# A change to a kernel

A Trainium2 kernel in Tile for eight cores. Each change is traced through the code before it is run; then its result is given, and at the end why.

## The inputs

From the reference program:

~~~python
D_MODEL = 2048
BATCH = 1
SEQ = 256
DEPTH = 1
GLA_HEADS = 4
GLA_DK = 128
GLA_DV = 256
GLA_RANK = 16
GLA_GATE_TEMP = 16.0
GLA_CHUNK = 64
GLA_K = GLA_HEADS * GLA_DK
GLA_V = GLA_HEADS * GLA_DV
MOBA_HEADS = 8
MOBA_HD = 128
MOBA_W = MOBA_HEADS * MOBA_HD
MOBA_BLOCK = 256
MOBA_TOPK = 3
MOBA_QCHUNK = 32
IN_SIZES = (GLA_K, GLA_K, GLA_V, GLA_V, GLA_RANK, MOBA_W, MOBA_W, MOBA_W, D_MODEL, D_MODEL)
IN_WIDTH = sum(IN_SIZES)
FFN_DIM = 5632
CONV_WIDTH = 3
N_MOD = 6
EPS = 1e-6
kernel_name = "hybrid_gla_moba_convffn_block"
_drawn_inputs = setup_float32
def setup_float32(seed: int = 0) -> dict:
    key = jax.random.key(0)
    ks = jax.random.split(key, 20)
    D, L = D_MODEL, DEPTH
    def w(k, shape, fan_in, s=1.0):
        return jax.random.normal(k, shape, jnp.float32) * (s * fan_in ** -0.5)
    def gain(k, shape):
        return 1.0 + 0.05 * jax.random.normal(k, shape, jnp.float32)
    return {
        "x": jax.random.normal(ks[0], (BATCH, SEQ, D), jnp.float32),
        "c": jax.random.normal(ks[1], (BATCH, D), jnp.float32),
        "w_ada": w(ks[2], (L, D, N_MOD * D), D, 0.5),
        "b_ada": 0.02 * jax.random.normal(ks[3], (L, N_MOD * D), jnp.float32),
        "g_pre_mix": gain(ks[4], (L, D)),
        "w_in": w(ks[5], (L, D, IN_WIDTH), D),
        "w_alpha_up": w(ks[6], (L, GLA_RANK, GLA_K), GLA_RANK),
        "b_alpha": 0.1 * jax.random.normal(ks[7], (L, GLA_K), jnp.float32),
        "g_gla_head": gain(ks[8], (L, GLA_DV)),
        "w_gla_out": w(ks[9], (L, GLA_V, D), GLA_V),
        "w_moba_out": w(ks[10], (L, MOBA_W, D), MOBA_W),
        "w_o": w(ks[11], (L, D, D), D),
        "g_post_mix": gain(ks[12], (L, D)),
        "g_pre_ffn": gain(ks[13], (L, D)),
        "w_up": w(ks[14], (L, D, 2 * FFN_DIM), D),
        "w_conv": w(ks[15], (L, CONV_WIDTH, 2 * FFN_DIM), CONV_WIDTH),
        "b_conv": 0.02 * jax.random.normal(ks[16], (L, 2 * FFN_DIM), jnp.float32),
        "w_down": w(ks[17], (L, FFN_DIM, D), FFN_DIM),
        "g_post_ffn": gain(ks[18], (L, D)),
    }
def setup_float32(seed=0):
    import zlib
    import numpy as np
    out = dict(_drawn_inputs(seed))
    spreads = {}
    factors = {'b_alpha': 4.361,
     'g_gla_head': 4.412,
     'g_post_mix': 3.842,
     'g_pre_ffn': 2.85,
     'b_conv': 7.648,
     'g_post_ffn': 4.078}
    for name, (base, spread) in spreads.items():
        noise = np.random.default_rng([zlib.crc32(name.encode()), seed]).standard_normal(out[name].shape)
        drawn = base * np.exp(spread * noise) if base else spread * noise
        out[name] = __import__('jax').numpy.asarray(drawn.astype(out[name].dtype))
    for name, factor in factors.items():
        out[name] = (out[name] * factor).astype(out[name].dtype)
    return out
def setup_inputs():
    return {k: jnp.asarray(v).astype(jnp.bfloat16) for k, v in setup_float32(0).items()}
~~~

## The kernel

This version passes the check below.

~~~python
from concourse import bass, mybir
from concourse.masks import make_identity
from concourse.replica_groups import get_cc_xor_peer_info
ALL = ("core_a", "core_b", "hbm")
QUAD = ("core_a", "core_b")
G8 = [list(range(8))]
F32 = mybir.dt.float32
BF = mybir.dt.bfloat16
ACT = mybir.ActivationFunctionType
OP = mybir.AluOpType
AX = mybir.AxisListType
ET = mybir.EngineType
D = 2048
T = 256
KT = 16
TOK = 32
HT = 16
TH = 128
EPS = 1e-6
FC = 704
BL = 32
NB = T // BL
CLAMP = 2.0**57
DEPTH = 4
def input_shard_spec():
    return {
        "b_alpha": (None, QUAD),
        "w_alpha_up": (None, None, QUAD),
        "w_gla_out": (None, None, ALL),
        "w_moba_out": (None, None, ALL),
        "w_o": (None, None, ALL),
        "w_down": (None, None, ALL),
    }
def kernel(tc, ins, outs):
    nc = tc.nc
    V, S, P, TE, SY = nc.vector, nc.scalar, nc.gpsimd, nc.tensor, nc.sync
    order_dep = mybir.DependencyInfo(mybir.DependencyClass.NoSync, mybir.DependencyReason.DATA)
    sync_dep = mybir.DependencyInfo(mybir.DependencyClass.Sync, mybir.DependencyReason.DATA)
    with tc.sbuf_pool(name="wt", bufs=1) as wp, tc.sbuf_pool(name="sb", bufs=1) as sp, tc.psum_pool(
        name="ps", bufs=8
    ) as pp, tc.manual_schedule(engines={ET.PE, ET.Activation, ET.DVE, ET.SP}):
        def bank(dt=F32):
            b = pp.tile([128, 512], F32, name="bank", tag="bank", bufs=6)
            return b if dt == F32 else b[:].bitcast(dt)
        def rows16(v):
            return v[:, :].rearrange("o (k p) -> (o k) p", p=128)
        S.preload_act_table_set("natural_log_exp_and_others")
        wo = wp.tile([128, KT, 256], BF, name="wo")
        SY.dma_start(out=wo[:, 0:6], in_=ins["w_o"][0, 0:768, :].rearrange("(k p) c -> p k c", p=128))
        pid = nc.snap(nc.partition_id())
        x_own = sp.tile([128, 2, 256], BF, name="x_own", tag="x_own")
        vec = sp.tile([44, 128], BF, name="vec")
        S.dma_start(out=vec[0:16, :], in_=rows16(ins["c"]))
        S.dma_start(out=vec[16:32, :], in_=rows16(ins["g_pre_mix"]))
        badar = ins["b_ada"][0, :].rearrange("(m r t p) -> m r t p", m=6, r=8, p=128)
        for t in range(2):
            S.dma_start(
                out=vec[32 + 6 * t : 38 + 6 * t, :],
                in_=badar[:, bass.ds(pid, 1), t, :].rearrange("m r p -> m (r p)"),
            )
        wga = sp.tile([128, 2, 16], BF, name="wga")
        S.dma_start(
            out=wga[:],
            in_=ins["w_in"][0, bass.ds(pid * 256, 256), 3072:3088].rearrange("(t p) c -> p t c", p=128),
        )
        h = SY.snap(pid // 2)
        par = nc.snap(pid % 2)
        stream, held, depth = [], [], [DEPTH]
        def load(dst, src):
            i = SY.dma_start(out=dst, in_=src)
            stream.append(i)
            if len(stream) > depth[0]:
                tc.add_manual_dep(i.ins, stream[-1 - depth[0]].ins.name, sync_dep, reason="bounded weight stream")
            while held:
                tc.add_manual_dep(i.ins, held.pop().ins.name, sync_dep, reason="an exchange goes first")
        def load_k(dst, src, piece=4):
            k = dst.shape[1]
            src = src.rearrange("(k p) c -> p k c", p=128)
            for a in range(0, k, piece):
                b = min(k, a + piece)
                load(dst[:, a:b, :], src[:, a:b, :])
        w_ada, w_in, w_up = ins["w_ada"], ins["w_in"], ins["w_up"]
        def ada_block(m, k0=0, t=None, k1=KT):
            t = t or wp.tile([128, KT, 256], BF, name=f"ada{m}", tag="blk", bufs=3)
            load_k(t[:, k0:k1], w_ada[0, k0 * 128 : k1 * 128, bass.ds(pid * 256 + m * D, 256)])
            return t
        ada1 = wp.tile([128, KT, 256], BF, name="ada1", tag="blk", bufs=3)
        load_k(ada1[:, 0:4], w_ada[0, 0:512, bass.ds(pid * 256 + D, 256)])
        SY.dma_start(
            out=x_own[:],
            in_=ins["x"][0, :, :].rearrange("(a r t) (g n) -> r (t g) a n", a=2, t=HT, g=8)[
                bass.ds(pid, 1)
            ].rearrange("r q a n -> q (r a) n"),
        )
        wa = {1: ada_block(1, 4, ada1), 0: ada_block(0)}
        ident = sp.tile([128, 128], BF, name="ident")
        make_identity(nc, ident[:])
        identf = sp.tile([128, 128], F32, name="identf")
        P.tensor_copy(identf[:], ident[:])
        gsum = sp.tile([128, HT, 8], F32, name="gsum")
        P.memset(gsum[:], 1.0 / D)
        P.affine_select(out=gsum[:], in_=gsum[:], compare_op=OP.is_ge, fill=0.0, base=0, pattern=[[-8, HT], [0, 8]], channel_multiplier=1)
        P.affine_select(out=gsum[:], in_=gsum[:], compare_op=OP.is_ge, fill=0.0, base=7, pattern=[[8, HT], [0, 8]], channel_multiplier=-1)
        ones = sp.tile([128, 128], BF, name="ones")
        P.memset(ones[:], 1.0 / 256)
        mneg = sp.tile([128, 128], BF, name="mneg")
        P.memset(mneg[:], 0.0)
        P.affine_select(out=mneg[:], in_=mneg[:], compare_op=OP.is_ge, fill=-1e30, base=0, pattern=[[-1, 128]], channel_multiplier=1)
        mtri = sp.tile([128, 128], F32, name="mtri")
        P.memset(mtri[:], 1.0)
        P.affine_select(out=mtri[:], in_=mtri[:], compare_op=OP.is_ge, fill=0.0, base=0, pattern=[[1, 128]], channel_multiplier=-1)
        zeros = sp.tile([128, T], F32, name="zeros")
        P.memset(zeros[:], 0.0)
        eps = sp.tile([128, 1], F32, name="eps")
        P.memset(eps[:], EPS)
        wgp = sp.tile([128, KT, 32], BF, name="wgp")
        P.memset(wgp[:], 0.0)
        wau4 = sp.tile([128, 128], BF, name="wau4")
        P.memset(wau4[:], 0.0)
        wau = sp.tile([16, 128], BF, name="wau")
        P.dma_start(out=wau[:], in_=ins["w_alpha_up"][0, :, :])
        vec2 = sp.tile([9, 128], BF, name="vec2")
        for i, g in enumerate(("g_post_mix", "g_pre_ffn", "g_post_ffn")):
            P.dma_start(out=vec2[2 * i : 2 * i + 2, :], in_=rows16(ins[g])[bass.ds(pid * 2, 2)])
        P.dma_start(out=vec2[6:8, :], in_=rows16(ins["g_gla_head"]))
        P.dma_start(out=vec2[8:9, :], in_=ins["b_alpha"][:, :])
        cvr = sp.tile([4, 2 * FC], BF, name="cvr")
        for i in range(2):
            P.dma_start(
                out=cvr[0:3, i * FC : (i + 1) * FC], in_=ins["w_conv"][0, :, bass.ds(pid * FC + i * 8 * FC, FC)]
            )
            P.dma_start(
                out=cvr[3:4, i * FC : (i + 1) * FC], in_=ins["b_conv"][:, bass.ds(pid * FC + i * 8 * FC, FC)]
            )
        def warm(n):
            b = bank()
            for _ in range(n):
                TE.matmul(b[:, 0:128], ident[:], ident[:], start=True, stop=True)
        def rstd(sums):
            w = sums.shape[1]
            b = bank()
            TE.matmul(b[:, 0:w], gsum[:].rearrange("p t g -> p (t g)"), sums, start=True, stop=True)
            r = sp.tile([128, 4], F32, name="rstd", tag="rstd", bufs=4)
            S.activation(r[:, 0:w], b[:, 0:w], ACT.Ln, bias=eps[:])
            S.activation(r[:, 2 : 2 + w], r[:, 0:w], ACT.Exp, scale=-0.5)
            return r[:, 2 : 2 + w]
        junk = sp.tile([128, 512], BF, name="junk", tag="junk")
        xs = sp.tile([128, 2], F32, name="xs")
        for a in range(2):
            S.activation(junk[:, a * 256 : (a + 1) * 256], x_own[:, a, :], ACT.Square, accum_out=xs[:, a : a + 1])
        r0 = rstd(xs[:])
        xn = sp.tile([128, 512], BF, name="xn")
        for a in range(2):
            V.tensor_scalar(xn[:, a * 256 : (a + 1) * 256], x_own[:, a, :], r0[:, a : a + 1], None, OP.mult)
        vps = bank(BF)
        TE.transpose(vps[:, 0:44], vec[:, :], ident[0:44, 0:44])
        vt = sp.tile([128, 44], F32, name="vt")
        V.tensor_copy(vt[:], vps[:, 0:44])
        ct = vt[:, 0:16]
        xps = bank(BF)
        for j in range(4):
            TE.transpose(xps[:, j * 128 : (j + 1) * 128], xn[:, j * 128 : (j + 1) * 128], ident[:])
        mine0 = sp.tile([128, 512], BF, name="mine0", tag="mine0")
        xall = sp.tile([128, 8, 512], BF, name="xall", tag="xall")
        for a in range(2):
            for j in range(2):
                V.tensor_tensor(
                    mine0[:].rearrange("p (g j a t) -> p a j g t", g=8, j=2, a=2)[:, a, j],
                    xps[:, (2 * a + j) * 128 : (2 * a + j + 1) * 128].rearrange("p (t g) -> p g t", g=8),
                    vt[:, 16 + j : 32 : 2].unsqueeze(2).to_broadcast([128, 8, HT]),
                    OP.mult,
                )
        ce = sp.tile([128, 16], F32, name="ce")
        S.activation(ce[:], ct, ACT.Exp, scale=-1.0)
        V.tensor_scalar_add(ce[:], ce[:], 1.0)
        V.reciprocal(ce[:], ce[:])
        cs = sp.tile([128, 16], BF, name="cs")
        V.tensor_tensor(cs[:], ct, ce[:], OP.mult)
        last_trigger = {}
        def exchange(dst, src, name, behind=(), after=None, **kw):
            block = nc.cur_bb.bb
            start = len(block.instructions)
            with tc.collective(replica_groups=G8, shared_outs=[dst], sems=1, stream=name) as cc:
                (recv,) = cc.sems
                inc = cc.remote_dma_broadcast_einops(dst, src, remote_sem=recv, **kw)
                made = [i for i in block.instructions[start:] if i.engine == ET.Pool]
                last_trigger[name] = made[-1]
                if after is not None:
                    tc.add_manual_dep(made[-1], after.ins.name, sync_dep, reason="weights go first")
                for other, whole in behind:
                    for i in made if whole else made[-1:]:
                        tc.add_manual_dep(i, last_trigger[other].name, order_dep, reason="order of the exchanges")
                cc.wait_inc(recv, inc, acquire=[dst])
        def gather(dst, src, name, behind=(), after=None):
            exchange(dst, src, name, behind, after, repeat="R p f -> S p R f")
        def scatter(dst, src, name):
            exchange(dst, src, name, rearrange="R p S f -> S p R f")
        modp = sp.tile([128, 44], F32, name="modp")
        def mods_mm(ms):
            b = bank()
            for m in ms:
                for t in range(2):
                    for k in range(KT):
                        TE.matmul(
                            b[:, 2 * m + t : 2 * m + t + 1],
                            wa[m][:, k, t * 128 : (t + 1) * 128],
                            cs[:, k : k + 1],
                            start=(k == 0),
                            stop=(k == KT - 1),
                        )
            return b
        def mods_add(ms, b):
            for m in ms:
                o = 2 * m if m < 2 else 2 * m + 32
                i = V.tensor_tensor(modp[:, o : o + 2], b[:, 2 * m : 2 * m + 2], vt[:, 32 + m : 39 + m : 6], OP.add)
            return i
        first_load = P.tensor_copy(modp[:, 4:36].rearrange("p (t c) -> p t c", t=2), wga[:])
        mb = mods_mm((1, 0))
        warm(28)
        gather(xall[:], mine0[:], "x")
        ready = mods_add((1, 0), mb)
        mall = sp.tile([128, 8, 36], F32, name="mall")
        gather(mall[:], modp[:, 0:36], "m")
        wproj = wp.tile([128, KT, 768], BF, name="wproj", tag="big")
        q4, hs = SY.snap(pid // 4), SY.snap(h % 2)
        c0 = SY.snap(q4 * 256 + hs * 512 + par * (q4 * 256 + 3088 - hs * 256))
        c2 = SY.snap(h * 256 + 2048 + par * (4112 - 2048))
        c3 = SY.snap(h * 256 + 1024 + par * (5136 - 1024))
        held.append(first_load)
        load_k(wproj[:, 0:4, 0:256], w_in[0, 0:512, bass.ds(c0, 256)])
        held.append(ready)
        load_k(wproj[:, 4:, 0:256], w_in[0, 512:, bass.ds(c0, 256)])
        load_k(wproj[:, :, 256:512], w_in[0, :, bass.ds(c2, 256)])
        load_k(wproj[:, :, 512:768], w_in[0, :, bass.ds(c3, 256)])
        wg = []
        for i in range(2):
            t = wp.tile([128, KT, 256], BF, name=f"wg{i}", tag=f"wg{i}")
            load_k(t, w_in[0, :, bass.ds(pid * 256 + 6160 + i * D, 256)])
            wg.append(t)
        wy = wp.tile([128, 2, 8, 256], BF, name="wy", tag="wy")
        load_k(wy[:, 0], ins["w_gla_out"][0, :, :])
        load_k(wy[:, 1], ins["w_moba_out"][0, :, :])
        for j in range(4):
            P.tensor_copy(wau4[32 * j : 32 * j + 16, :], wau[:])
        sc1 = sp.tile([128, KT], F32, name="sc1")
        sh1 = sp.tile([128, KT], F32, name="sh1")
        V.tensor_scalar_add(sc1[:].rearrange("p (c t) -> p c t", t=2), mall[:, :, 2:4], 1.0)
        V.tensor_copy(sh1[:].rearrange("p (c t) -> p c t", t=2), mall[:, :, 0:2])
        hT = sp.tile([128, KT, T], BF, name="hT", tag="hT")
        for k in range(KT):
            src = xall[:, :, k * TOK : (k + 1) * TOK].rearrange("p c (a t) -> p c a t", a=2)
            dst = hT[:, k, :].rearrange("p (a c t) -> p c a t", a=2, c=8)
            if k % 4 in (0, 2) or k == 3:
                V.tensor_scalar(dst, src, sc1[:, k : k + 1], sh1[:, k : k + 1], OP.mult, OP.add)
            elif k % 4 == 1:
                S.activation(dst, src, ACT.Identity, bias=sh1[:, k : k + 1], scale=sc1[:, k : k + 1])
            else:
                P.tensor_scalar(dst, src, sc1[:, k : k + 1], sh1[:, k : k + 1], OP.mult, OP.add)
        P.tensor_copy(
            wgp[:, :, 0:16].rearrange("p (c t) n -> p c t n", c=8), mall[:, :, 4:36].rearrange("p c (t n) -> p c t n", t=2)
        )
        vt2 = sp.tile([128, 9], F32, name="vt2")
        def more_columns():
            v2s = bank(BF)
            TE.transpose(v2s[:, 0:9], vec2[:, :], ident[0:9, 0:9])
            V.tensor_copy(vt2[:], v2s[:, 0:9])
        xc = sp.tile([128, 2, 256], BF, name="xc", tag="x_own")
        P.dma_start(out=xc[:], in_=ins["x"][0, :, bass.ds(pid * 256, 256)].rearrange("(u p) n -> p u n", p=128))
        tiles = [(0, j * 128, 128) for j in range(5)] + [(1, FC + j * 128, 128) for j in range(5)]
        cv = sp.tile([128, 11, 4], F32, name="cv")
        def conv_columns():
            cvb = bank(BF)
            for q in range(10):
                a = tiles[q][1]
                TE.transpose(cvb[:, q * 4 : q * 4 + 4], cvr[:, a : a + 128], ident[0:4, 0:4])
            TE.transpose(cvb[0:64, 40:44], cvr[:, 640:704], ident[0:4, 0:4])
            TE.transpose(cvb[64:128, 40:44], cvr[:, FC + 640 : FC + 704], ident[0:4, 0:4])
            V.tensor_copy(cv[:].rearrange("p a b -> p (a b)"), cvb[:, 0:44])
        def projT(b, w, half=None, start=True, stop=True):
            for k in range(KT):
                if k == KT // 2 and half:
                    half()
                TE.matmul(b, w(k), hT[:, k, :], start=(start and k == 0), stop=(stop and k == KT - 1))
        def col(a):
            return lambda k: wproj[:, k, a * 128 : (a + 1) * 128]
        vsb = sp.tile([128, 2, 256], BF, name="vsb")
        def values_mm(b, tt, k0=0, k1=KT):
            for k in range(k0, k1):
                TE.matmul(
                    b[:, 0:256],
                    hT[:, k, tt * 128 : (tt + 1) * 128],
                    wproj[:, k, 512:768],
                    start=(k == 0),
                    stop=(k == KT - 1),
                )
        sg = sp.tile([128, 2, 512], F32, name="sg")
        def gate_mm():
            for u in range(2):
                for a in range(2):
                    for t in range(2):
                        c = (2 * t + a) * TH
                        for k in range(KT):
                            TE.matmul(
                                gb[u][:, c : c + TH],
                                wg[a][:, k, t * 128 : (t + 1) * 128],
                                hT[:, k, u * TH : (u + 1) * TH],
                                start=(c == 0 and k == 0),
                                stop=(c == 3 * TH and k == KT - 1),
                            )
                            yield
        def fill(work, n=128):
            for _ in range(n):
                if next(work, 0) == 0:
                    break
        def sigmoid(dst, src):
            V.tensor_scalar(dst, src, -40.0, None, OP.max)
            S.activation(dst, dst, ACT.Exp, scale=-1.0)
            S.activation(dst, dst, ACT.Ln, bias=1.0)
            S.activation(dst, dst, ACT.Exp, scale=-1.0)
        mineo = sp.tile([128, 2, 2, TH], BF, name="mineo")
        def t1(name, w=T):
            return sp.tile([128, w], F32, name=name, tag="t1", bufs=8)
        def low_rank():
            gab = bank()
            for k in range(KT):
                j = k % 4
                TE.matmul(
                    gab[32 * j : 32 * j + 32, 0:T],
                    wgp[:, k, :],
                    hT[:, k, :],
                    start=(k < 4),
                    stop=(k >= KT - 4),
                    tile_position=(0, 32 * j),
                )
            gaT = sp.tile([128, T], BF, name="gaT", tag="junk")
            V.tensor_copy(gaT[:], gab[:, 0:T])
            return gaT
        gs = sp.tile([128, 512], F32, name="gs", tag="gs")
        def decay(zb, gr, bqk, qsend, qkp, hp, other):
            zab = t1("zab")
            S.activation(zab[:], zb[:, 0:T], ACT.Abs, bias=vt2[:, 8:9])
            zmn = t1("zmn")
            V.tensor_scalar(zmn[:], zb[:, 0:T], vt2[:, 8:9], 0.0, OP.add, OP.min)
            V.tensor_copy(qsend[:].unsqueeze(1), bqk[:, bass.ds(other, 1)])
            V.tensor_copy(qkp[:, 0:1], bqk[:, bass.ds(hp, 1)])
            S.activation(zab[:], zab[:], ACT.Exp, scale=-1.0)
            S.activation(zab[:], zab[:], ACT.Ln, bias=1.0)
            V.tensor_tensor(zmn[:], zmn[:], zab[:], OP.subtract)
            cb = t1("cb")
            V.tensor_tensor_scan(cb[:], zeros[:], zmn[:], 0.0, OP.add, OP.add)
            cr = sp.tile([128, NB], F32, name="cr")
            V.tensor_scalar(cr[:], cb[:, BL // 2 - 1 : T : BL], 1.0 / 16, None, OP.mult)
            qd = t1("qd")
            V.tensor_tensor(
                qd[:].rearrange("p (i t) -> p i t", i=NB),
                cb[:].rearrange("p (i t) -> p i t", i=NB),
                cb[:, BL // 2 - 1 : T : BL].unsqueeze(2).to_broadcast([128, NB, BL]),
                OP.subtract,
            )
            return cb, cr, qd
        def gla(bq, bk, b2, vb, b4, b5, b6, dec, work):
            cb, cr, qd = dec
            stb = [b4, b5]
            kds = []
            for i in range(NB):
                n = (i + 1) * BL
                kd = sp.tile([128, T], F32, name="kd", tag="kd", bufs=NB)
                S.activation(kd[:, 0:n], cb[:, 0:n], ACT.Exp, bias=cr[:, i : i + 1], scale=-1.0 / 16)
                kds.append(kd)
                if i == 3:
                    S.activation(qd[:], qd[:], ACT.Exp, scale=1.0 / 16)
            gq = t1("gq")
            S.activation(gq[:].unsqueeze(1), qkp[:, bass.ds(hp, 1)], ACT.Copy, scale=128.0**-0.5)
            S.activation(gs[:], gs[:], ACT.Exp, scale=-1.0)
            S.activation(gs[:], gs[:], ACT.Ln, bias=1.0)
            qt = sp.tile([128, T], BF, name="qt")
            V.scalar_tensor_tensor(qt[:], qd[:], CLAMP, gq[:], OP.min, OP.mult)
            gk = t1("gk")
            V.tensor_copy(gk[:].unsqueeze(1), qkp[:, bass.ds(other, 1)])
            values_mm(vb, 0)
            S.copy(vsb[:, 0], vb[:, 0:256])
            S.activation(gs[:], gs[:], ACT.Exp, scale=-1.0)
            gs4 = gs[:].rearrange("p (a u t) -> p u a t", a=2, u=2)
            b24 = b2[:].rearrange("p (a u t) -> p u a t", a=2, u=2)
            vb1 = b6
            ktls = []
            def keys(i):
                n = (i + 1) * BL
                kd = kds[i]
                ktl = sp.tile([128, T], BF, name="ktl", tag="ktl", bufs=6)
                V.scalar_tensor_tensor(ktl[:, 0:n], kd[:, 0:n], CLAMP, gk[:, 0:n], OP.min, OP.mult)
                ktls.append(ktl)
            def scores(i):
                n = (i + 1) * BL
                ktl = ktls[i]
                u = i // 4
                for jt in range(u + 1):
                    m = min(128, n - jt * 128)
                    TE.matmul(
                        stb[u][0:m, jt * 128 + (i % 4) * BL : jt * 128 + (i % 4 + 1) * BL],
                        ktl[:, jt * 128 : jt * 128 + m],
                        qt[:, i * BL : (i + 1) * BL],
                        start=True,
                        stop=True,
                    )
            at = sp.tile([128, 3, 128], BF, name="at")
            def outputs(u):
                ob = vb if u else bq
                for dv in range(2):
                    for jt in range(u + 1):
                        TE.matmul(
                            ob[:, dv * TH : (dv + 1) * TH],
                            vsb[:, jt, dv * 128 : (dv + 1) * 128],
                            at[:, u + jt, :],
                            start=(jt == 0),
                            stop=(jt == u),
                        )
                osq = sp.tile([128, T], BF, name="osq", tag="osq", bufs=2)
                S.activation(osq[:], ob[:, 0:T], ACT.Square)
                gu = gs4[:, u]
                for dv in range(2):
                    V.scalar_tensor_tensor(
                        gu[:, dv], ob[:, dv * TH : (dv + 1) * TH], vt2[:, 6 + dv : 7 + dv], gu[:, dv], OP.mult, OP.mult
                    )
                return osq, gu
            def finish(u, osq, gu):
                rb = stb[u]
                for dv in range(2):
                    TE.matmul(rb[:, 0:TH], ones[:], osq[:, dv * TH : (dv + 1) * TH], start=(dv == 0), stop=(dv == 1))
                rs = t1("rs", TH)
                S.activation(rs[:], rb[:, 0:TH], ACT.Ln, bias=eps[:])
                S.activation(rs[:], rs[:], ACT.Exp, scale=-0.5)
                V.tensor_tensor(mineo[:, u], gu, rs[:].unsqueeze(1).to_broadcast([128, 2, TH]), OP.mult)
            for i in range(5):
                keys(i)
            values_mm(vb1, 1, 0, 2)
            for i in range(4):
                fill(work, i)
                scores(i)
                values_mm(vb1, 1, 2 + i, 3 + i)
            keys(5)
            V.tensor_tensor(at[:, 0], stb[0][:, 0:128], mtri[:], OP.mult)
            V.tensor_tensor(gs4[:, 0], b24[:, 0], gs4[:, 0], OP.mult)
            keys(6)
            scores(4)
            values_mm(vb1, 1, 6, 10)
            o0 = outputs(0)
            scores(5)
            keys(7)
            V.tensor_tensor(gs4[:, 1], b24[:, 1], gs4[:, 1], OP.mult)
            values_mm(vb1, 1, 10, 13)
            scores(6)
            finish(0, *o0)
            values_mm(vb1, 1, 13)
            fill(work, 6)
            scores(7)
            S.copy(vsb[:, 1], vb1[:, 0:256])
            S.copy(at[:, 1], stb[1][:, 0:128])
            V.tensor_tensor(at[:, 2], stb[1][:, 128:256], mtri[:], OP.mult)
            fill(work, 12)
            o1 = outputs(1)
            fill(work, 12)
            finish(1, *o1)
            fill(work, 28)
        def moba(bq, bk, b2, vb, b4, b5, b6, work):
            sc = 128.0**-0.5
            mq = sp.tile([128, 512], BF, name="mq")
            mk = sp.tile([128, 512], BF, name="mk")
            V.tensor_copy(mk[:], b2[:])
            for a, b in enumerate((bq, bk)):
                S.copy(mq[:, a * T : (a + 1) * T], b[:, 0:T])
            pts = sp.tile([128, 3, 2, 128], BF, name="pts")
            pns = []
            values_mm(vb, 0)
            for it in (0, 1):
                n = (it + 1) * 128
                sb = b5 if it else b4
                for a in range(2):
                    TE.matmul(
                        sb[:, a * T : a * T + n],
                        mq[:, a * T + it * 128 : a * T + (it + 1) * 128],
                        mk[:, a * T : a * T + n],
                        start=True,
                        stop=False,
                    )
                    TE.matmul(sb[:, a * T + n - 128 : a * T + n], ident[:], mneg[:], start=False, stop=True)
                st = sp.tile([128, 8], F32, name="st", tag="st", bufs=2)
                s3 = sb[:].rearrange("p (a n) -> p a n", a=2)[:, :, 0:n]
                V.tensor_reduce(st[:, 0:2], s3, AX.X, OP.max)
                V.tensor_scalar(st[:, 2:4], st[:, 0:2], -sc, None, OP.mult)
                ss = sp.tile([128, 2, T], F32, name="ss", tag="kd2", bufs=2)
                for a in range(2):
                    S.activation(
                        ss[:, a, 0:n], s3[:, a], ACT.Exp, bias=st[:, 2 + a : 3 + a], scale=sc, accum_out=st[:, 4 + a : 5 + a]
                    )
                pns.append((it, n, st, ss))
            S.copy(vsb[:, 0], vb[:, 0:256])
            vb1 = b6
            values_mm(vb1, 1)
            for it, n, st, ss in pns:
                V.reciprocal(st[:, 6:8], st[:, 4:6])
                pn = sp.tile([128, 2, T], BF, name="pn", tag="pn", bufs=2)
                V.tensor_tensor(
                    pn[:, :, 0:n], ss[:, :, 0:n], st[:, 6:8].unsqueeze(2).to_broadcast([128, 2, n]), OP.mult
                )
                ptb = (vb if it else bq)[:].bitcast(BF)
                fill(work, 7 * it)
                for jt in range(it + 1):
                    for a in range(2):
                        q = jt * 2 + a
                        TE.transpose(ptb[:, q * 128 : (q + 1) * 128], pn[:, a, jt * 128 : (jt + 1) * 128], ident[:])
                ptf = pts[:].rearrange("p q a i -> p q (a i)")
                if it == 0:
                    V.tensor_copy(ptf[:, 0], ptb[:, 0:256])
                else:
                    for jt in range(2):
                        S.copy(ptf[:, 1 + jt], ptb[:, jt * 256 : (jt + 1) * 256])
                if it == 1:
                    V.tensor_copy(vsb[:, 1], vb1[:, 0:256])
                fill(work, 12)
                mob = b4 if it else b2
                for a in range(2):
                    for jt in range(it + 1):
                        TE.matmul(
                            mob[:, a * TH : (a + 1) * TH],
                            vsb[:, jt, a * 128 : (a + 1) * 128],
                            pts[:, it + jt, a, :],
                            start=(jt == 0),
                            stop=(jt == it),
                        )
                S.copy(mineo[:, it].rearrange("p a t -> p (a t)"), mob[:, 0:T])
            fill(work, 33)
        gb = [pp.tile([128, 512], F32, name=f"gb{a}", tag="gbank", bufs=2) for a in range(2)]
        bq = bank()
        bk = bq[:, T:512]
        projT(bq[:, 0:T], col(0), stop=False)
        gaT = low_rank()
        more_columns()
        zb = bank()
        projT(
            bk, col(1), lambda: TE.matmul(zb[:, 0:T], wau4[:], gaT[:], start=True, stop=True), start=False
        )
        hp = nc.snap((pid // 2) % 2)
        other = nc.snap(1 - hp)
        bqk = bq[:].rearrange("p (a t) -> p a t", a=2)
        qsend = sp.tile([128, T], BF, name="qsend", tag="t1", bufs=8)
        qkp = sp.tile([128, 2, T], BF, name="qkp", tag="gtr")
        b2 = bank()
        dec = decay(zb, b2, bqk, qsend, qkp, hp, other)
        with tc.collective(replica_groups=G8, shared_outs=[qkp[:, 1]], sems=1, stream="qk") as cc:
            (recv,) = cc.sems
            for arm in tc.SwitchCoreId([ET.Pool]):
                peer = get_cc_xor_peer_info(arm.logical, 2, node_id_4=arm.node_id_4)
                cc.remote_dma(
                    qkp[:, 1],
                    qsend[:],
                    remote_sem=recv,
                    pid=peer.peer_pid,
                    routing_id=peer.peer_routing_id,
                    dma_engine_mask=peer.peer_dma_mask,
                )
            cc.wait_inc(recv, 16, acquire=[qkp[:, 1]])
        projT(b2[:, 0:T], col(2), stop=False)
        projT(b2[:, T:512], col(3), start=False)
        vb = gb[1]
        b4, b5, b6 = (bank() for _ in range(3))
        for b, n in ((gb[0], 1), (vb, 1), (b4, 128), (b5, 256), (b6, 1)):
            V.memset(b[:, 0:n], 0.0)
        V.tensor_scalar(gs[:], b2[:], -40.0, None, OP.max)
        with tc.If(par == 0) as which:
            work = gate_mm()
            gla(bq, bk, b2, vb, b4, b5, b6, dec, work)
        with which.Else():
            work = gate_mm()
            moba(bq, bk, b2, vb, b4, b5, b6, work)
        oall2 = sp.tile([128, 2, 8, 2 * TH], BF, name="oall", tag="xall")
        oall = [oall2[:, u] for u in range(2)]
        for u in range(2):
            gather(oall[u], mineo[:, u].rearrange("p a t -> p (a t)"), f"o{u}")
        sigmoid(sg[:, 0, :], gb[0][:])
        wa[2] = ada_block(2)
        load_k(wo[:, 6:], ins["w_o"][0, 768:, :], 5)
        mg = sp.tile([128, 2, 2, TH], BF, name="mg")
        mgall = wp.tile([128, 2, 8, 2 * TH], BF, name="mgall", tag="big")
        sg5 = sg[:].rearrange("p u (t a n) -> p u t a n", t=2, a=2)
        def mix(u):
            ends = []
            for t in range(2):
                b = bank()
                for a in range(2):
                    for i in range(8):
                        TE.matmul(
                            b[:, a * TH : (a + 1) * TH],
                            wy[:, a, i, t * 128 : (t + 1) * 128],
                            oall[u][:, 2 * (i // 2) + a, (i % 2) * TH : (i % 2 + 1) * TH],
                            start=(i == 0),
                            stop=(i == 7),
                        )
                sgt = sg5[:, u, t]
                ends.append(V.tensor_tensor(sgt, b[:, 0 : 2 * TH].rearrange("p (a n) -> p a n", a=2), sgt, OP.mult))
                V.tensor_tensor(mg[:, u, t, :], sgt[:, 0], sgt[:, 1], OP.add)
            gather(mgall[:, u], mg[:, u].rearrange("p t n -> p (t n)"), f"mg{u}")
            held.append(ends[0])
        def spread(colv):
            cw = sp.tile([128, 2, 128], F32, name="cw", tag="junk")
            V.tensor_copy(cw[:], colv.unsqueeze(2).to_broadcast([128, 2, 128]))
            return cw
        def own_row(dst, cw):
            b = bank()
            for j in range(2):
                TE.matmul(b[:, j * 128 : (j + 1) * 128], cw[:, j], identf[:], start=True, stop=True)
            S.copy(dst, b[:, 0:256])
        def square(src, q):
            sqj = sp.tile([128, 256], BF, name="sqj", tag="junk2")
            return S.activation(sqj[:], src, ACT.Square, accum_out=q)
        def gained(src, gain):
            yg = sp.tile([128, 256], F32, name="yg", tag="yg", bufs=2)
            V.tensor_tensor(yg[:], src, gain, OP.mult)
            return yg
        def power(src):
            r = sp.tile([128, 2], F32, name="pw", tag="pw", bufs=4)
            S.activation(r[:, 0:1], src, ACT.Ln, bias=eps[:], scale=1.0 / D)
            S.activation(r[:, 1:2], r[:, 0:1], ACT.Exp, scale=-0.5)
            return r[:, 1:2]
        st = sp.tile([128, 2, 4], F32, name="st1")
        stall = sp.tile([128, 2, 8, 4], F32, name="stall")
        tot = sp.tile([128, 2, 4], F32, name="tot")
        gtr = sp.tile([128, 256], F32, name="gtr", tag="gtr")
        gtc = sp.tile([128, 6], F32, name="gtc")
        x1 = sp.tile([128, 2, 256], F32, name="x1", tag="gs")
        xn2 = sp.tile([128, 2, 256], BF, name="xn2", tag="xn")
        mineh = sp.tile([128, 2, 256], BF, name="mineh", tag="mine0")
        hall = wp.tile([128, 2, 8, 256], BF, name="hall", tag="wg0")
        wup = wp.tile([128, KT, 2 * FC], BF, name="wup")
        for u in range(2):
            square(xc[:, u, :], st[:, u, 3:4])
        def product(u):
            b = bank()
            for k in range(KT):
                TE.matmul(
                    b[:, 0:256],
                    mgall[:, u, k // 2, (k % 2) * TH : (k % 2 + 1) * TH],
                    wo[:, k, :],
                    start=(k == 0),
                    stop=(k == KT - 1),
                )
            return b[:, 0:256]
        def cross(u, yg):
            j2 = sp.tile([128, 256], BF, name="j2", tag="junk3")
            return V.scalar_tensor_tensor(j2[:], yg[:], 2.0, xc[:, u, :], OP.mult, OP.mult, accum_out=st[:, u, 2:3])
        def sums(u):
            V.tensor_reduce(tot[:, u], stall[:, u].rearrange("p c s -> p s c"), AX.X, OP.add)
            return power(tot[:, u, 0:1])
        def second(u, yg, r):
            ms = sp.tile([128, 2], F32, name="ms", tag="ms", bufs=2)
            V.tensor_scalar(ms[:, 0:1], tot[:, u, 1:2], r, tot[:, u, 2:3], OP.mult, OP.add)
            V.tensor_scalar(ms[:, 1:2], ms[:, 0:1], r, tot[:, u, 3:4], OP.mult, OP.add)
            V.tensor_scalar_max(ms[:, 1:2], ms[:, 1:2], 0.0)
            r2 = power(ms[:, 1:2])
            V.scalar_tensor_tensor(x1[:, u, :], yg[:], r, xc[:, u, :], OP.mult, OP.add)
            return r2
        def turned(u):
            hps = [bank(BF)[:, 0:128] for _ in range(2)]
            for j in range(2):
                TE.transpose(hps[j], xn2[:, u, j * 128 : (j + 1) * 128], ident[:])
            return hps
        def hand_out(u, hps):
            V.tensor_scalar(mineh[:, u, 0:128], hps[0], gtc[:, 2:3], gtc[:, 4:5], OP.mult, OP.add)
            S.activation(mineh[:, u, 128:256], hps[1], ACT.Identity, bias=gtc[:, 5:6], scale=gtc[:, 3:4])
            gather(hall[:, u], mineh[:, u], f"h{u}")
        def load_up(a, b, piece, which=(1, 0)):
            for i in which:
                load_k(
                    wup[:, :, i * FC + a : i * FC + b],
                    w_up[0, :, bass.ds(pid * FC + (i * 8 * FC + a), b - a)],
                    piece,
                )
        def mods(m):
            mods_add((m,), mods_mm((m,)))
        fill(work, 4)
        mix(0)
        wa[4] = ada_block(4)
        fill(work)
        sigmoid(sg[:, 1, :], gb[1][:])
        mods(2)
        V.tensor_tensor(gtc[:, 0:2], modp[:, 36:38], vt2[:, 0:2], OP.mult)
        cw = spread(gtc[:, 0:2])
        mix(1)
        wa[3] = ada_block(3, k1=4)
        own_row(gtr[:], cw)
        y0 = product(0)
        early = square(y0, st[:, 0, 0:1])
        yg0 = gained(y0, gtr[:])
        square(yg0[:], st[:, 0, 1:2])
        late = cross(0, yg0)
        gather(stall[:, 0], st[:, 0], "st0")
        held.append(early)
        ada_block(3, 4, wa[3], 8)
        held.append(late)
        ada_block(3, 8, wa[3])
        warm(12)
        conv_columns()
        warm(12)
        y1 = product(1)
        b4, b3 = mods_mm((4,)), mods_mm((3,))
        r2 = second(0, yg0, sums(0))
        yg1 = gained(y1, gtr[:])
        square(y1, st[:, 1, 0:1])
        V.tensor_scalar(xn2[:, 0, :], x1[:, 0, :], r2, None, OP.mult)
        square(yg1[:], st[:, 1, 1:2])
        cross(1, yg1)
        gather(stall[:, 1], st[:, 1], "st1")
        V.scalar_tensor_tensor(gtc[:, 2:4], b4[:, 8:10], 1.0, vt[:, 36:43:6], OP.add, OP.add)
        V.tensor_tensor(gtc[:, 4:6], b3[:, 6:8], vt[:, 35:42:6], OP.add)
        V.tensor_tensor(gtc[:, 2:4], gtc[:, 2:4], vt2[:, 2:4], OP.mult)
        hps = turned(0)
        hand_out(0, hps)
        load_up(384, FC, 3)
        warm(40)
        tiles = [(0, j * 128, 128) for j in range(5)] + [(1, FC + j * 128, 128) for j in range(5)]
        wmix = wp.tile([128, KT, 128], BF, name="wmix")
        def up_mm(dst, q, us, start=False, stop=False, ks=range(KT)):
            for k in ks:
                TE.matmul(
                    dst[:, us.start * TH : us.stop * TH].rearrange("p (u t) -> p u t", t=TH),
                    wmix[:, k, :] if q == 10 else wup[:, k, tiles[q][1] : tiles[q][1] + 128],
                    hall[:, us, k // 2, (k % 2) * TH : (k % 2 + 1) * TH],
                    start=start and k == 0,
                    stop=stop and k == KT - 1,
                )
        up = [pp.tile([128, 512], F32, name=f"up{a}", tag="gbank", bufs=2) for a in range(2)]
        place = {9: up[0][:, 0:T], 8: up[0][:, T:512], 4: up[1][:, 0:T], 3: up[1][:, T:512]}
        halves = slice(0, 1), slice(1, 2)
        r2 = second(1, yg1, sums(1))
        held.append(V.tensor_scalar(xn2[:, 1, :], x1[:, 1, :], r2, None, OP.mult))
        def up_two(a, b, ks):
            for k in ks:
                up_mm(place[a], a, halves[0], start=True, ks=(k,))
                up_mm(place[b], b, halves[0], ks=(k,))
        up_two(9, 8, range(3))
        hps = turned(1)
        hand_out(1, hps)
        up_two(9, 8, range(3, KT))
        S.preload_act_table_set("gelu_apprx_tanh_and_others")
        depth[0] = 6
        load_up(0, 384, 3)
        wa[5] = ada_block(5)
        wd = wp.tile([128, 44, 256], BF, name="wd", tag="big")
        wdr = ins["w_down"][0, :, :].rearrange("(c f) n -> f c n", c=8)
        order = (4, 3, 5, 2, 1, 0)
        for j in order:
            if j == 5:
                for q in range(2):
                    load(wd[64 * q : 64 * q + 64, 40:44, :], wdr[640:704, q:8:2])
                continue
            for c in (0, 4):
                load(wd[:, 8 * j + c : 8 * j + c + 4, :], wdr[j * 128 : (j + 1) * 128, c : c + 4])
        def mixed_tile():
            for a in range(2):
                V.tensor_copy(wmix[:, :, a * 64 : (a + 1) * 64], wup[:, :, a * FC + 640 : (a + 1) * FC])
        def conv(b, q):
            o = t1("cvo")
            S.activation(o[:], b, ACT.Identity, bias=cv[:, q, 3:4], scale=cv[:, q, 2:3])
            for d in (1, 2):
                V.scalar_tensor_tensor(o[:, d:], b[:, 0 : T - d], cv[:, q, 2 - d : 3 - d], o[:, d:], OP.mult, OP.add)
            return o
        act = sp.tile([128, 6, T], BF, name="act")
        acts = {}
        for a, tag in (((4, 3), "wg1"), ((5, 2), "wy"), ((1, 0), "wo")):
            n = 9 if a[0] == 5 else 8
            t = wp.tile([128, n + 8, T], BF, name=f"act{tag}", tag=tag)
            acts[a[0]], acts[a[1]] = t[:, 0:n], t[:, n : n + 8]
        up_two(4, 3, range(9))
        up_mm(place[9], 9, halves[1])
        up_mm(place[8], 8, halves[1], stop=True)
        up_mm(place[4], 4, halves[0], ks=range(9, KT))
        up_mm(place[4], 4, halves[1])
        up_mm(place[3], 3, halves[0], ks=range(9, KT))
        up_mm(place[3], 3, halves[1], stop=True)
        mixed_tile()
        gates = {}
        gates = {}
        def share(j):
            if j == 5:
                S.copy(act[64:128, 5, :], act[0:64, 5, :])
                for q in range(2):
                    p = slice(64 * q, 64 * q + 64)
                    gather(acts[5][p, 1 - q : 9 - q], act[p, 5, :], f"act5{q}")
            elif j < 2:
                gather(acts[j][:, :, 0:TH], act[:, j, 0:TH], f"act{j}")
            else:
                gather(acts[j], act[:, j, :], f"act{j}")
        def gelu(dst, src):
            lastg.append(S.activation(dst, src, ACT.Gelu_apprx_tanh))
        def stages(q, o):
            if q == 10:
                gg = t1("gg")
                def both():
                    gelu(gg[0:64, :], o[64:128, :])
                    V.tensor_tensor(act[0:64, 5, :], o[0:64, :], gg[0:64, :], OP.mult)
                    share(5)
                return both
            if q >= 5:
                gates[q - 5] = gg = t1("gg")
                return lambda: gelu(gg[:], o[:])
            def product():
                V.tensor_tensor(act[:, q, :], o[:], gates[q][:], OP.mult)
                share(q)
            return product
        lastg, behind = [], []
        for q in (9, 8, 4, 3, 10, 7, 6, 5, 2, 1, 0):
            if q not in place:
                place[q] = bank()[:, 0:T]
                up_mm(place[q], q, slice(0, 2), start=True, stop=True)
            rest = stages(q, conv(place[q], q))
            for late in behind:
                late()
            behind = [rest] if q >= 5 else []
            if q < 5:
                rest()
        pre = S.preload_act_table_set("natural_log_exp_and_others")
        tc.add_manual_dep(pre.ins, lastg[-1].ins.name, sync_dep, reason="table after the last gelu")
        fin = sp.tile([128, 2, 256], BF, name="fin")
        oa = sp.tile([128, 2, 8, 256], BF, name="oa", tag="xall")
        gt2r = sp.tile([128, 256], F32, name="gt2r", tag="gtr")
        sd = sp.tile([128, 2], F32, name="sd")
        sdall = sp.tile([128, 2, 8], F32, name="sdall")
        yb = [bank()[:, 0:256] for _ in range(2)]
        def down(j, u, c0=0, c1=8):
            for c in range(c0, c1):
                if j == 5 and c % 2 == 0:
                    continue
                TE.matmul(
                    yb[u],
                    acts[j][:, c, u * TH : (u + 1) * TH],
                    wd[:, 40 + c // 2 if j == 5 else 8 * j + c, :],
                    start=(j == order[0] and c == 0),
                    stop=(j == order[-1] and c == 7),
                )
        for j in (1, 0):
            gather(acts[j][:, :, TH:], act[:, j, TH:], f"act{j}b", [("act0", False)], stream[-4])
        mods(5)
        V.tensor_tensor(gtc[:, 0:2], modp[:, 42:44], vt2[:, 4:6], OP.mult)
        cw = spread(gtc[:, 0:2])
        ygs = {}
        def squares(u):
            square(yb[u], sd[:, u : u + 1])
            gather(sdall[:, u].unsqueeze(2), sd[:, u : u + 1], f"sd{u}", [("act0", True)])
        def rows(u):
            ss = sp.tile([128, 1], F32, name="ss1", tag="ss1", bufs=2)
            V.tensor_reduce(ss[:], sdall[:, u], AX.X, OP.add)
            return power(ss[:])
        def last(u, yg, r):
            return V.scalar_tensor_tensor(fin[:, u, :], yg[:], r, x1[:, u, :], OP.mult, OP.add)
        def spread_out(u, p):
            gather(oa[p : p + 64, u], fin[p : p + 64, u, :], f"out{u}{p}", [("act0", True), ("sd1", False)])
        def store(u, p):
            return SY.dma_start(
                out=outs[0][0, u * TH + p : u * TH + p + 64, :], in_=oa[p : p + 64, u].rearrange("p c n -> p (c n)")
            )
        for j in (4, 3, 5):
            for u in range(2):
                down(j, u)
        own_row(gt2r[:], cw)
        for j, u in ((2, 0), (2, 1), (1, 0), (0, 0)):
            down(j, u)
        squares(0)
        yg0 = gained(yb[0], gt2r[:])
        for j in (1, 0):
            down(j, 1)
        last(0, yg0, rows(0))
        squares(1)
        for p in (0, 64):
            spread_out(0, p)
        store(0, 0)
        yg1 = gained(yb[1], gt2r[:])
        done = last(1, yg1, rows(1))
        for p in (0, 64):
            spread_out(1, p)
        tc.add_manual_dep(store(0, 64).ins, done.ins.name, sync_dep, reason="an exchange goes first")
        for p in (0, 64):
            store(1, p)
~~~

## The check

Each version is built for the chip and then run in the instruction-level simulator with its race detector on. The run must end, and the outputs must be finite and agree with the reference within bounds. A version can fail by a data race, a semaphore race, a deadlock, NaN or inf, wrong values, a read of memory that it has not written, or a refusal by the build. The simulator fills memory that was never written with NaN and refuses most reads of bytes that still belong to an earlier tile. Tile gives a tile its slot at its first write; tiles of one tag take their slots in the order in which the code first writes them, while other ready work may be reordered; a deadlock over slots is found when the kernel is built.

## Change 1, to the kernel above

~~~diff
--- before.py
+++ after.py
@@ -1,6 +1,7 @@
 from concourse import bass, mybir
 from concourse.masks import make_identity
-from concourse.replica_groups import get_cc_xor_peer_info
+from concourse.libnrt import CoreAddress, get_dma_mask_from_physical
+from concourse.replica_groups import get_cc_xor_peer_info, logical_to_physical_core_id
 ALL = ("core_a", "core_b", "hbm")
 QUAD = ("core_a", "core_b")
 G8 = [list(range(8))]
@@ -852,12 +853,30 @@
             return power(ss[:])
         def last(u, yg, r):
             return V.scalar_tensor_tensor(fin[:, u, :], yg[:], r, x1[:, u, :], OP.mult, OP.add)
-        def spread_out(u, p):
-            gather(oa[p : p + 64, u], fin[p : p + 64, u, :], f"out{u}{p}", [("act0", True), ("sd1", False)])
         def store(u, p):
             return SY.dma_start(
                 out=outs[0][0, u * TH + p : u * TH + p + 64, :], in_=oa[p : p + 64, u].rearrange("p c n -> p (c n)")
             )
+        def to_root(cc, u):
+            for arm in tc.SwitchCoreId([ET.Pool, ET.SP]):
+                rank = arm.logical % 8
+                phys = [
+                    logical_to_physical_core_id(arm.logical - rank + r, arm.node_id_4) for r in range(8)
+                ]
+                masks = [get_dma_mask_from_physical(p, phys[0]) for p in phys]
+                root = CoreAddress.from_physical(phys[0])
+                cc.remote_dma(
+                    oa[:, u, rank],
+                    fin[:, u],
+                    remote_sem=cc.sems[u],
+                    pid=root.pnc,
+                    routing_id=root.rid,
+                    dma_engine_mask=masks[rank],
+                )
+                if rank == 0:
+                    cc.wait_inc(cc.sems[u], sum(m.bit_count() for m in masks), acquire=[oa[:, u]])
+                    for p in (0, 64):
+                        store(u, p)
         for j in (4, 3, 5):
             for u in range(2):
                 down(j, u)
@@ -870,13 +889,13 @@
             down(j, 1)
         last(0, yg0, rows(0))
         squares(1)
-        for p in (0, 64):
-            spread_out(0, p)
-        store(0, 0)
-        yg1 = gained(yb[1], gt2r[:])
-        done = last(1, yg1, rows(1))
-        for p in (0, 64):
-            spread_out(1, p)
-        tc.add_manual_dep(store(0, 64).ins, done.ins.name, sync_dep, reason="an exchange goes first")
-        for p in (0, 64):
-            store(1, p)
+        block = nc.cur_bb.bb
+        start = len(block.instructions)
+        with tc.collective(replica_groups=G8, shared_outs=[oa[:]], sems=2, stream="out") as cc:
+            for i in block.instructions[start:]:
+                if i.engine == ET.Pool:
+                    tc.add_manual_dep(i, last_trigger["act0"].name, order_dep, reason="order of the exchanges")
+            to_root(cc, 0)
+            yg1 = gained(yb[1], gt2r[:])
+            last(1, yg1, rows(1))
+            to_root(cc, 1)
~~~

### Trace

1. Hunks in order.
 - Imports: adds `CoreAddress`, `get_dma_mask_from_physical` and `logical_to_physical_core_id`.
 - `spread_out` goes; `to_root(cc, u)` comes. It touches `oa[:, u, rank]`, `fin[:, u]`, `cc.sems[u]` and `outs[0]`, on Pool and SP.
 - Tail: four gathers `out00`, `out064`, `out10`, `out640`-style and their order edges go, with the `done` edge. One collective `"out"` with two semaphores, two calls of `to_root`, and `last(1, ...)` between them come. No PSUM bank, tag or tile size changes.

2. Shapes. `oa` is [128, 2, 8, 256], so `oa[:, u, rank]` is [128, 256] bf16, and `fin[:, u]` is [128, 256] bf16. Equal, 512 bytes per partition, both in SBUF. For rank 0 the destination is columns 0..255 of the half, for rank 3 columns 768..1023, for rank 7 columns 1792..2047. Core `pid` holds model columns `pid * 256` onward (`xc` is loaded from `bass.ds(pid * 256, 256)`). The old gather put source R at `oa[..., R, :]`, so the order is the same provided `arm.logical % 8` equals `pid`, which the replica group 0..7 supports.

3. Stores. `store(u, p)` sends `oa[p : p + 64, u]` viewed [64, 2048] to rows `u*128 + p`. Trips: (0,0) rows 0..63, (0,64) rows 64..127, (1,0) rows 128..191, (1,64) rows 192..255. All 256 rows are covered once, on rank 0. Dim 0 is the only partition dim. DMA rules hold.

4. Is `fin` ready when sent? `last(0, yg0, rows(0))` writes `fin[:, 0]` on DVE before the first `to_root` in the code; `last(1, yg1, rows(1))` writes `fin[:, 1]` before the second. `cc.remote_dma` names `fin[:, u]` as source, so the read-after-write is visible to Tile. The DVE write to `fin[:, 1]` while half 0 is being sent touches the other 512 bytes per partition. No overlap.

5. Semaphore counts. Root receives on `cc.sems[u]` from eight senders, itself included, each with `masks[rank]`; the wait asks for `sum(m.bit_count() for m in masks)`. With 16 bits per mask that is 128. Does this disagree with the `qk` exchange, which waits for the constant 16 after one `remote_dma`? It agrees if that peer mask has 16 bits and each engine in the mask adds one. The Trainium skill says that each participating engine's last descriptor posts +1 and only the full count means that all has landed. It does not say how a remote mask is padded. The sender uses the very list entry that the root sums, so the two sides are consistent per engine.

6. Can different increments meet the wait? `cc.sems[0]` takes only half 0, `cc.sems[1]` only half 1. Each sender contributes once to each, and the total is reached only when all eight have finished. A fast half-1 sender cannot satisfy the half-0 wait. That is the rule of one semaphore per item in flight.

7. Does a remote write reach root's `oa` too early? `oa` shares tag `xall` with `oall`, whose last readers are the `mix` matmuls, far earlier. The collective is opened with `shared_outs=[oa[:]]`, the same mechanism the gathers used for their destinations. Sends of half 1 write `oa[:, 1]` while root's SP may still read `oa[:, 0]` for its stores; the byte ranges per partition are 0..4095 and 4096..8191, disjoint.

8. Removed order edges. The old gathers stood behind `act0` wholly and behind the trigger of `sd1`. The new loop puts the opening Pool instructions behind `last_trigger["act0"]`; the edge to `sd1` is gone. Could Pool block in half 0 ahead of the `sd1` trigger, and never end? Half 0 needs `fin[:, 0]`, which needs `sdall[:, 0]`, `yb[0]`, `gt2r` and `x1`; none of these needs `sd1`. So Pool would move on and then fire `sd1`. Half 1 needs `fin[:, 1]`, hence `sdall[:, 1]`, hence `sd1`, and that chain is by data. `act0b` and `act1b` feed only `yb[1]`, and stand earlier in the code. No cycle appears.

9. Root's wait. The `wait_inc` and the stores sit in the arm for rank 0. If Pool or SP of root stalls for half 0, the other seven cores need nothing more from root for their half-0 sends: its readiness was given at opening. Root's own send precedes its wait in the same arm. Before half 1, every core needs `sd1` from root; that gather is earlier in the code than the switch, and by step 8 half 0 can finish either way provided `sd1` is not the thing awaited. The half-0 wait awaits only half-0 sends. It terminates.

10. SP and the removed `done` edge. It held `store(0, 64)` back so that an exchange went first; it protected timing. The stores now follow the wait with `acquire=[oa[:, u]]`, which covers their bytes. Weight loads on SP precede the switch, and nothing after it depends on SP. The switch lists both engines used inside, `ET.Pool` and `ET.SP`.

11. Non-root cores. They neither wait nor store, and never read their `oa`. Does the check need `outs[0]` on all eight? Previously every core stored the whole output, so seven copies were redundant; now seven cores leave `outs[0]` unwritten. The lines that decide which core's output is compared are not printed. If all were compared, NaN would be found.

12. Weighing. Riskiest new access: root's reads of `oa[:, u]`, closed by `cc.wait_inc(cc.sems[u], sum(...), acquire=[oa[:, u]])`. No printed line shows a race, cycle or illegal operand. The remaining doubts are the unwritten outputs of seven cores and the builder's acceptance of a wait in a single arm. The forecast is a pass, with moderate confidence.

Verdict before the run: it passes the check (chance of passing: 62 in 100).

### Result

The version passed the check.

## Why change 1 passed

A near version read memory that it had not written, or went out of bounds:

~~~text
concourse.bass_interp.WorkerFailure: Worker process crashed during simulation: 2 (exit code 1), 3 (exit code 1), 4 (exit code 1), 5 (exit code 1), 6 (exit code 1), 7 (exit code 1)
Worker 2 raised RuntimeError: Attempt to read data for sbuf tensor oa_2321 (id: 149) accessed memory that's potentially conflicting with
- oall_1421 (line 577, id: 91)
(The other workers' errors are in this exception's `raised`, and on stderr.)
~~~

From that version to this one:

~~~diff
--- before.py
+++ after.py
@@ -854,6 +854,10 @@
         def last(u, yg, r):
             return V.scalar_tensor_tensor(fin[:, u, :], yg[:], r, x1[:, u, :], OP.mult, OP.add)
+        def store(u, p):
+            return SY.dma_start(
+                out=outs[0][0, u * TH + p : u * TH + p + 64, :], in_=oa[p : p + 64, u].rearrange("p c n -> p (c n)")
+            )
         def to_root(cc, u):
-            for arm in tc.SwitchCoreId([ET.Pool]):
+            for arm in tc.SwitchCoreId([ET.Pool, ET.SP]):
                 rank = arm.logical % 8
                 phys = [
@@ -872,8 +876,6 @@
                 if rank == 0:
                     cc.wait_inc(cc.sems[u], sum(m.bit_count() for m in masks), acquire=[oa[:, u]])
-        def store(u, p):
-            return SY.dma_start(
-                out=outs[0][0, u * TH + p : u * TH + p + 64, :], in_=oa[p : p + 64, u].rearrange("p c n -> p (c n)")
-            )
+                    for p in (0, 64):
+                        store(u, p)
         for j in (4, 3, 5):
             for u in range(2):
@@ -895,9 +897,5 @@
                     tc.add_manual_dep(i, last_trigger["act0"].name, order_dep, reason="order of the exchanges")
             to_root(cc, 0)
-            for p in (0, 64):
-                store(0, p)
             yg1 = gained(yb[1], gt2r[:])
             last(1, yg1, rows(1))
             to_root(cc, 1)
-            for p in (0, 64):
-                store(1, p)
~~~

The easiest break is the read of `oa` on cores that receive nothing. All eight senders target `root = CoreAddress.from_physical(phys[0])`, so only rank 0's `oa` is ever filled.

The line that keeps this right is `store(u, p)` placed under `if rank == 0:`, directly after `cc.wait_inc(cc.sems[u], sum(m.bit_count() for m in masks), acquire=[oa[:, u]])`, with `ET.SP` added to `tc.SwitchCoreId([ET.Pool, ET.SP])` because `store` issues `SY.dma_start`. By default the wait itself holds no engine; root's later reads and writes of `oa[:, u]` wait for the count, and these stores are such reads.

In the near version the stores stood after the switch, on every core. There `oa` shares `tag="xall"` with `oall2`, named `oall`. On the other cores nothing had written `oa`, so its bytes still belonged to the earlier tile. The message reports that overlap: a read of `oa_2321` "potentially conflicting with" `oall_1421`. It prints the error of worker 2 and lists workers 2 to 7 as crashed; it does not say why worker 1 is not in the list.

The pass also shows that an `outs[0]` written by rank 0 alone satisfies the check.

On a chip. No chip run of this version is shown, and a pass in the simulator leaves that open.

The trace in hindsight. The forecast was right. Steps 9 and 11 came nearest the deciding fact: stores in the rank 0 arm, and other cores that "never read their `oa`".

Step 9 is wrong only where "If Pool or SP of root stalls" allows the wait to stall Pool: by default `wait_inc` executes nothing and holds no engine, and the stores that SP issues wait for the count. The rest of the step and its conclusion stand.

Step 1 misnames a gather: by `f"out{u}{p}"` the four were `out00`, `out064`, `out10` and `out164`, and none was `out640`. Nothing later rests on the name.

Step 5's 128 assumed 16-bit masks; the masks are not printed, and the sum needs no such value. Step 7 rested on the unseen handling of `shared_outs`. Step 12 doubted a wait in a single arm and seven unwritten outputs; the pass settles both for this check. Step 7 named the shared tag `xall` but did not carry it to the non-root cores.

To carry over. When an all-core gather becomes a send to one core, check that every later read of the destination runs on that core alone, for example in its arm, behind its acquire; on a core that receives nothing and has not written the tile itself, the tile's bytes are unwritten or still belong to an earlier tile, here the previous tile of its tag.
